# A change to a kernel

A Trainium2 kernel in Tile. Each change is traced through the code before it is run; then its result is given, and at the end why.

## The inputs

From the reference program:

~~~python
D_MODEL = 1024
BATCH = 1
SEQ = 1024
DEPTH = 2
CTX_LEN = 256
GRID_W = 64
N_EVEN = (DEPTH + 1) // 2
N_ODD = DEPTH // 2
A_GROUPS = 4
A_GROUP_DIM = 128
A_WIDTH = A_GROUPS * A_GROUP_DIM
A_CHUNK = 128
B_HEADS = 4
B_HEAD_DIM = 128
B_WIDTH = B_HEADS * B_HEAD_DIM
B_CONV = 3
GDN_CHUNK = 64
AB_SPLITS = (A_WIDTH, 2 * A_WIDTH, 2 * A_WIDTH + 3 * B_WIDTH, 2 * A_WIDTH + 4 * B_WIDTH,
             2 * A_WIDTH + 4 * B_WIDTH + 2 * B_HEADS)
AB_IN = 2 * A_WIDTH + 4 * B_WIDTH + 4 * B_HEADS
AB_MIX = A_WIDTH + B_WIDTH
C_HEADS = 8
C_NOPE = 128
C_ROPE = 64
C_VDIM = 128
C_Q_LORA = 384
C_KV_LORA = 256
C_IN = C_Q_LORA + C_KV_LORA + C_ROPE
Q_BLOCK = 128
ROPE_THETA = 10000.0
D_FF = 2816
FFN_CONV = 3
EPS = 1e-6
kernel_name = 'hybrid_gmlp_gdn_mla_convffn_prefix'
~~~

The reference program's inputs, by name, type and shape:

~~~text
x: float32 [1, 1024, 1024]
c: float32 [1, 1024]
ctx: float32 [1, 256, 1024]
c_ctx: float32 [1024]
ada_w: float32 [2, 1024, 6144]
ada_b: float32 [2, 6144]
norm1_g: float32 [2, 1024]
norm2_g: float32 [2, 1024]
ab_w_in: float32 [1, 1024, 3088]
a_ln_g: float32 [1, 512]
a_ln_b: float32 [1, 512]
a_ws: float32 [1, 4, 128, 128]
a_bs: float32 [1, 4, 128]
b_conv_w: float32 [1, 3, 1536]
b_a_log: float32 [1, 2, 4]
b_dt_bias: float32 [1, 2, 4]
b_norm_g: float32 [1, 128]
ab_w_out: float32 [1, 1024, 1024]
mla_w_in: float32 [1, 1024, 704]
mla_q_norm_g: float32 [1, 384]
mla_kv_norm_g: float32 [1, 256]
mla_w_uq: float32 [1, 384, 1536]
mla_w_ukv: float32 [1, 256, 2048]
mla_w_out: float32 [1, 1024, 1024]
ffn_w_up: float32 [2, 1024, 5632]
ffn_conv_w: float32 [2, 3, 5632]
ffn_w_down: float32 [2, 2816, 1024]
final_g: float32 [1024]
~~~

## The kernel

This version passes the check below. Parts that the changes do not touch are left out, as marked.

~~~python
import math
from contextlib import ExitStack
import concourse.bass as bass
import concourse.tile as tile
from concourse import mybir
F32 = mybir.dt.float32
F32R = mybir.dt.float32r
AF = mybir.ActivationFunctionType
ALU = mybir.AluOpType
AX = mybir.AxisListType
PSUM = bass.MemoryType.PSUM
DRAM = bass.MemoryType.DRAM
P = 128
D = 1024
KD = D // P
SEQ = 1024
CTX = 256
NT = SEQ + CTX
NC = NT // P
# ... lines 20 to 22 left out
NH = 4
CHN = [(0, 256), (256, 512), (768, 512)]
ROUNDS = [[0, 1, 2, 9], [3, 8, 4, 7], [5, 6]]
# ... lines 26 to 28 left out
QLT = 3
KVT = 2
def f(ap):
    return ap.bitcast(F32)
def bc(ap, axis, n):
    a = ap.unsqueeze(axis)
    shape = list(a.shape)
    shape[axis] = n
    return a.broadcast_to(shape)
def drain(*gens):
    for g in gens:
        for _ in g:
            pass
def weave(main, fill, n=1, rest=True):
    for _ in main:
        for _ in range(n):
            next(fill, None)
    if rest:
        drain(fill)
def par(*gens):
    alive = True
    while alive:
        alive = False
        for g, n in gens:
            for _ in range(n):
                if next(g, self_end) is not self_end:
                    alive = True
        yield
self_end = object()
def chain(*gens):
    for g in gens:
        yield from g
class Kern:
    def stream(self, pool, srcs, shape, tag, eng, bufs_raw=2, bufs=2):
        made = {}
        def get(i):
            if i not in made and i < len(srcs):
                made[i] = self.weights(pool, srcs[i], shape, tag, eng, bufs_raw, bufs)
            return made.get(i)
        return get
    def __init__(self, nc, tc, I, out, dbg=None):
        self.nc, self.tc, self.I, self.out, self.dbg = nc, tc, I, out, dbg or {}
# ... lines 71 to 80 left out
    def dump(self, name, ap):
        if name in self.dbg:
            self.nc.sync.dma_start(self.dbg[name], ap)
    def bank(self, name="b"):
        return self.ps.tile([P, 512], F32, tag="b", name=name)
# ... lines 86 to 93 left out
    def split(self, hi, lo, src, eng):
        self.cast(eng, hi, src)
        self.nc.vector.tensor_tensor(lo, src, f(hi), ALU.subtract)
    def mm3(self, ps, ws, xs, first=True, last=True):
        nc = self.nc
        n = len(ws)
        for i, ((wh, wl), (xh, xl)) in enumerate(zip(ws, xs)):
# ... lines 101 to 103 left out
    def weights(self, pool, src, shape, tag, eng, bufs_raw=2, bufs=2):
        nc = self.nc
        raw = pool.tile(shape, F32, tag=tag + "r", name=tag + "r", bufs=bufs_raw)
# ... lines 107 to 111 left out
    def temps(self, pool, tag="n", nsq=3, nt=2, nr=2):
        def get(name):
            t = {"m": "sq", "t": "sq"}.get(name, name)
            b = {"sq": nsq, "r": nr, "h": nt}.get(t, 1)
            return pool.tile([P, 512], F32, tag=tag + t, name=tag + name, bufs=b)
        return get
    def rnorm(self, tmp, xs, cn, d, res):
        nc = self.nc
        g = min(4, len(xs))
        ps = self.bank("nsum")
        last = {i % g: i for i in range(len(xs))}
        for i, x in enumerate(xs):
            sq = tmp("sq")[:, :cn]
# ... lines 125 to 147 left out
    def affine(self, t, k, gs, sh, hi, lo):
        self.nc.scalar.activation(t, t, AF.Identity, scale=gs[:, k:k + 1], bias=sh[:, k:k + 1])
        self.split(hi, lo, t, "pool")
    def mod_h(self, tmp, xs, cn, gs, sh, h):
        nc = self.nc
        res = []
        yield from self.rnorm(tmp, xs, cn, D, res)
        for k, x in enumerate(xs):
# ... lines 156 to 162 stand in the diff
            ps = self.bank("adat")
            for t in range(4):
                nc.tensor.transpose(ps[:, t * P:(t + 1) * P], m[:, t * P:(t + 1) * P], self.ident)
            md = self.mod[l][:, 4 * u:4 * u + 4, :]
            nc.vector.tensor_reduce(md, ps.rearrange("p (t g r) -> p t r g", t=4, g=4)[:, :, 0:2, :],
                                    axis=AX.X, op=ALU.add)
# ... lines 169 to 175 stand in the diff
                finish(*last)
                last = None
            if t == 0:
                m = self.cp.tile([P, 512], F32, tag="adam", name="adam", bufs=1)
            ps = self.bank("ada")[:, :P]
# ... lines 181 to 200 left out
    def ffn(self, l, hv, xv, segs, cs, first, g2, G, fill=None, tail=None):
# ... lines 202 to 205 left out
        with ExitStack() as es:
            wp = es.enter_context(tc.tile_pool(name="ffw", bufs=2))
# ... lines 208 to 260 left out
                raw = wp.tile([P, D], F32, tag="wur", name="wdr", bufs=3)
# ... lines 262 to 272 left out
            for gi, g in enumerate(groups):
# ... lines 274 to 282 left out
                for ci in g:
                    a = up(ci, first if ci == 0 else cs, pump)
                    if ci == g[-1]:
                        drain(prev)
# ... lines 287 to 291 left out
            if fill is not None:
                drain(fill)
            pend = iter(())
            for c0, cn in cs:
# ... lines 296 to 298 left out
                drain(pend)
# ... lines 300 to 302 left out
            drain(pend)
    def carve(self, sp, n):
        a = sp.tile([P, n], F32, tag="raw", name="ca")
        b = sp.tile([P, n], F32, tag="y0", name="cb")
# ... lines 307 to 309 left out
        def get(name):
            if name in cnt:
                cnt[name] += 1
                return a[:, h[cnt[name] % 2]] if name == "sq" else (b, c)[cnt[name] % 2][:, h[1]]
            return {"pt": c[:, h[0]], "m": a[:, h[0]], "t": a[:, h[1]], "r": b[:, h[0]]}[name]
# ... lines 315 to 317 left out
        for s0, sn, _ in segs:
# ... lines 319 to 323 left out
    def proj(self, w, hh, hl, c0, cn):
        ps = self.bank("proj")[:, :cn]
        self.mm3(ps, [(w[0][:, k, :], w[1][:, k, :]) for k in range(KD)],
                 [(hh[:, k, c0:c0 + cn], hl[:, k, c0:c0 + cn]) for k in range(KD)])
        return ps
    def mixer0(self, l0c, gp):
        nc, tc, I, dr = self.nc, self.tc, self.I, self.dr
        hp = tc.alloc_tile_pool(name="h0", bufs=1)
        hh = hp.tile([P, KD, NT], F32R, name="hh")
        hl = hp.tile([P, KD, NT], F32R, name="hl")
# ... lines 334 to 387 stand in the diff
        xs = []
        for c0, cn in CHN:
            x = xp.tile([P, KD, cn], F32, name=f"x0_{c0}")
            nc.sync.dma_start(x, I["x"][:, :, c0:c0 + cn])
            xs.append(x)
        for x, (c0, cn) in zip(xs, CHN):
            res = []
            drain(self.rnorm(tmps, [x[:, k, :] for k in range(KD)], cn, D, res))
            for k in range(KD):
                (nc.gpsimd if k % 3 == 2 else nc.vector).tensor_tensor(x[:, k, :], x[:, k, :], res[0], ALU.mult)
        drain(ada)
        self.consts()
        self.sh1, self.gs1 = self.modv(0, 0), self.gains(0, 1, self.ng[:, 0])
        for x, (c0, cn) in zip(xs, CHN):
            r = 1 if c0 < CTX else 0
            for k in range(KD):
                self.affine(x[:, k, :], k, self.gs1[:, r, :], self.sh1[:, r, :], hh[:, k, c0:c0 + cn],
# ... lines 405 to 411 stand in the diff
                for k in range(KD):
                    q = k % 4
                    nc.tensor.matmul(ps[32 * q:32 * q + 32, :cn], self.wab[:, k, :], f(h[:, k, c0:c0 + cn]),
# ... lines 415 to 424 stand in the diff
            if n == 0:
                get(i + 1)
            evac(ps, c0, cn)
            yield
    def conv_evac(self, ct, raw, y):
        def evac(ps, c0, cn):
            self.nc.scalar.activation(raw[:, c0:c0 + cn], ps, AF.Copy)
            self.nc.scalar.activation(y[:, c0:c0 + cn], ps, AF.Copy, scale=self.bconv[:, ct, 1:2])
        return evac
    def qk(self, get, i0, sp, hh, hl, kq):
        segs = [(0, CTX, 1), (CTX, SEQ, 0)]
        typ = 1 if i0 == 0 else 0
        y = [kq[:, 1 - typ, hd].rearrange("p c i -> p (c i)") for hd in range(NH)]
        ct = [NH * typ + hd for hd in range(NH)]
        room = lambda: sp.tile([P, NT], F32, tag="raw", name="raw")
        def finish(hd, raw):
            self.conv_taps(y[hd], raw, self.bconv[:, ct[hd], :], segs)
            self.act(y[hd], y[hd], AF.Silu)
        if i0 == 0:
            get(0)
            get(1)
            raws = [room(), room()]
            for c0, cn in CHN:
                for hd in range(2):
                    self.conv_evac(ct[hd], raws[hd], y[hd])(self.proj(get(hd), hh, hl, c0, cn), c0, cn)
                    yield
            get(2)
            for hd in range(2):
                finish(hd, raws[hd])
        for hd in range(2 if i0 == 0 else 0, NH):
            raw = room()
            yield from self.products(get, i0 + hd, hh, hl, self.conv_evac(ct[hd], raw, y[hd]))
            finish(hd, raw)
    def vtiles(self, get, i0, sp, hh, hl):
        segs = [(0, CTX, 1), (CTX, SEQ, 0)]
        tok = iter(())
# ... lines 461 to 477 stand in the diff
                nc.gpsimd.tensor_scalar(g, g, self.bng[:, 0:1], 0.0, op0=ALU.mult, op1=ALU.add)
                nc.sync.dma_start(self.dr["sg"][:, ct, c0:c0 + cn], g)
            yield from self.products(get, i0 + ct, hh, hl, evac)
    def l2norm(self, sp, kq, typ):
        nc, dr = self.nc, self.dr
        def finish(hd, ci, cc, sq):
            n = cc * P
            src = kq[:, 1 - typ, hd, ci:ci + cc, :].rearrange("p c i -> p (c i)")
# ... lines 486 to 490 left out
            nc.vector.tensor_scalar(m, ps, sc, EPS * sc, op0=ALU.mult, op1=ALU.add)
            self.rsqrt(r, m, sq)
            nc.gpsimd.tensor_tensor(src, src, r, ALU.mult)
            if ci == 8:
                nc.sync.dma_start(dr["t4"][:, :, 1 - typ, hd, :].rearrange("c p i -> p c i"), kq[:, 1 - typ, hd])
        pend, tok = None, iter(())
        for hd in range(NH):
# ... lines 498 to 518 stand in the diff
            ps = self.bank("tt")
            for c in range(cc):
                nc.tensor.transpose(ps[:, c * P:(c + 1) * P], src[:, ci + c, :], self.ident)
            t = pool.tile([P, 4, P], F32, tag="tok", name="tok")[:, :cc, :]
            nc.scalar.copy(t.rearrange("p c i -> p (c i)"), ps[:, :cc * P])
            nc.sync.dma_start(dst[ci:ci + cc, :, hd, :].rearrange("c p d -> p c d"), t)
            yield
    def gates(self, sp, gp, ab):
        nc, tc, I = self.nc, self.tc, self.I
# ... lines 528 to 534 left out
        self.act(nz, nz, AF.Ln, bias=1.0)
# ... lines 536 to 555 left out
        ps = self.bank("cum")
# ... lines 557 to 573 left out
        ps = self.bank("gct")
# ... lines 575 to 578 left out
    def gdn_load(self, sp, c):
        nc = self.nc
        rb = sp.tile([P, 8, P], F32, tag="rb", name="rb")
        nc.sync.dma_start(rb, self.gcd[c * 8:(c + 1) * 8, :].partition_broadcast(P))
        kq = sp.tile([P, 2, NH, P], F32, tag="kqc", name="kqc")
        nc.sync.dma_start(kq, self.dr["t4"][c, :, 0:2])
        return rb, kq
    def gdn_chunk(self, sp, c, rb, kq):
        nc, dr = self.nc, self.dr
# ... lines 588 to 613 left out
    def gdn_inv(self, bp, r):
        nc, dr = self.nc, self.dr
        chunks = ROUNDS[r]
        half = 16 * len(chunks)
# ... lines 618 to 626 left out
        nt = bp.tile([P, 32, 32], F32, name="nt", tag="nt")
        x = bp.tile([P, 32, 32], F32, name="xb", tag="xb")
        tmp = bp.tile([P, 256 + 16], F32, name="tmp", tag="tmp")
# ... lines 630 to 647 left out
    def block(t, c, d, b):
        for r, rd in enumerate(ROUNDS):
            if c in rd:
                p0 = d * 16 * len(rd) + rd.index(c) * 16 + b * 4
                return t[r, p0:p0 + 4].rearrange("n m c -> m n c")
    def proj_u(self, get, i0, sp, hh, hl):
        nc = self.nc
        for ct in range(4):
            def evac(ps, c0, cn):
                u = sp.tile([P, 512], F32, tag="u", name="u")[:, :cn]
# ... lines 658 to 670 stand in the diff
            rs = sp.tile([P, 1], F32, tag="rs", name="rs")
            nc.vector.bn_stats(st, v)
            nc.vector.bn_aggr(mv, st)
# ... lines 674 to 688 stand in the diff
        for c in range(NC):
            t0 = c * P
            u = sp.tile([P, 4, P], F32, tag="uu", name="uu")
            nc.sync.dma_start(u, dr["u"][:, :, t0:t0 + P])
# ... lines 693 to 702 stand in the diff
            prev = (c, v, u)
            yield
        mix(*prev)
# ... lines 706 to 712 stand in the diff
            d1 = gp.tile([P, 4, 64], F32, name=f"D1{i}")
            nc.gpsimd.memset(e, 0.0)
            nc.gpsimd.memset(d1, 0.0)
            Es.append(e)
            D1s.append(d1)
        chunk = lambda d, s: s if d == 0 else ((1 - s) if s < 2 else 11 - s)
        hsl = [slice(0, 4), slice(4, 8)]
        T = {}
        def loads(s):
# ... lines 722 to 728 stand in the diff
                    bs = slice(32 * b, 32 * b + 32)
                    nc.sync.dma_start(t["E"][bs, hsl[d], bs], self.block(dr["einv"], c, d, b))
                    if b // 2 == d:
                        nc.sync.dma_start(t["D1"][bs, :, 32 * (b % 2):32 * (b % 2) + 32], self.block(dr["dinv"], c, d, b))
                b = 2 - d
                nc.sync.dma_start(t["d2"][32 * b:32 * b + 32], self.block(dr["dinv"], c, d, b))
                nc.sync.dma_start(t["nm"][:, d], dr["na"][c, :, d, 0])
# ... lines 736 to 741 stand in the diff
            for name, b in (("ke", 1), ("kd", 2), ("qg", 2), ("wt", 1)):
                t[name] = sp.tile([P, 8, P], F32, tag=name, name=name, bufs=b)
            mg = self.merge(sp, t)
            next(mg)
# ... lines 746 to 755 left out
            drain(mg)
            yield
            for d in range(2):
                ps = self.bank("wt")
                for h in range(4):
                    i = 4 * d + h
# ... lines 762 to 769 stand in the diff
            t = T.pop(s)
            cs, E, t4 = t["cs"], t["E"], t["t4"]
            nxt = prep(s + 1) if s + 1 < NC else iter(())
            vn = sp.tile([P, 8, P], F32, tag="vn", name="vn", bufs=1)
            Sn = sp.tile([P, 8, P], F32, tag="S", name="S")
            for d in range(2):
                ps = self.bank("vn")
# ... lines 777 to 783 left out
                if d == 0:
                    drain(outs)
                next(nxt, None)
            for d in range(2):
                ps = self.bank("su")
                for h in range(4):
                    i = 4 * d + h
                    hs = slice(h * P, (h + 1) * P)
# ... lines 792 to 803 stand in the diff
                c = cs[d]
                ps = self.bank("oo")
# ... lines 806 to 811 left out
                if any(chunk(1 - d, q) == c for q in range(s)):
                    nc.vector.tensor_tensor(o[:, :, c, :], pv, o[:, :, c, :], ALU.add)
                    done.append(c)
                else:
                    nc.scalar.activation(o[:, :, c, :], pv, AF.Copy)
                next(nxt, None)
            if s + 2 < NC:
                loads(s + 2)
# ... lines 820 to 827 stand in the diff
        E, D1, d2, nm = t["E"], t["D1"], t["d2"], t["nm"]
        mm = lambda ps, l, r: nc.tensor.matmul(ps, l, r, start=True, stop=True, skip_group_check=True)
# ... lines 830 to 872 left out
    def gdn_out(self, sp, o, chunks):
# ... lines 874 to 876 left out
        for c in chunks:
            sq = sp.tile([P, 512], F32, tag="osq", name="osq")
# ... lines 879 to 883 left out
        for c, sq, sg in sqs:
            r = sp.tile([P, 512], F32, tag="osr", name="osr", bufs=1)
            m = sp.tile([P, 512], F32, tag="osm", name="osm", bufs=1)
            ps = self.bank("on")
            nc.tensor.matmul(ps, self.ones, sq, start=True, stop=True)
            nc.vector.tensor_scalar(m, ps, 1.0 / P, EPS, op0=ALU.mult, op1=ALU.add)
# ... lines 890 to 916 stand in the diff
                nc.vector.scalar_tensor_tensor(out=dst, in0=ps, scalar=g1[:, r, ot:ot + 1], in1=dst,
                                               op0=ALU.mult, op1=ALU.add)
                yield
    def mla_in(self, hh, hl, ckh, ckl, krh, krl, cqh, cql):
        nc, tc, I = self.nc, self.tc, self.I
        with ExitStack() as es:
            rp = es.enter_context(tc.tile_pool(name="r1", bufs=1))
            wp = es.enter_context(tc.tile_pool(name="w1", bufs=2))
            sp = es.enter_context(tc.tile_pool(name="s1", bufs=1))
            tmps = self.temps(sp, nr=1)
# ... lines 927 to 929 left out
            pend = iter(())
            get(0)
            get(1)
            for c0, cn in CHN:
                for t in range(KVT):
                    nc.scalar.copy(ckr[:, t, c0:c0 + cn], self.proj(get(t), hh, hl, c0, cn))
                drain(pend)
                pend = self.sub_norm(tmps, [ckr[:, t, c0:c0 + cn] for t in range(KVT)], cn, 256, self.kvg,
                                     lambda t, c0=c0, cn=cn: (ckh[:, t, c0:c0 + cn], ckl[:, t, c0:c0 + cn]))
                next(pend)
            for t in range(QLT):
                for i, (c0, cn) in enumerate(LAT):
# ... lines 942 to 944 left out
                    drain(pend)
                    if t == QLT - 1:
                        pend = self.sub_norm(tmps, [cqr[:, k, c0:c0 + cn] for k in range(QLT)], cn, 384, self.qg_,
                                             lambda k, c0=c0, cn=cn: (cqh[:, k, c0:c0 + cn], cql[:, k, c0:c0 + cn]))
                        next(pend)
            for c0, cn in CHN:
                ps = self.proj(get(5), hh, hl, c0, cn)
                drain(pend)
# ... lines 953 to 976 left out
        nc, tc, I, dr = self.nc, self.tc, self.I, self.dr
# ... lines 978 to 1007 left out
    def attention(self, ckh, ckl, krh, krl, o, fq, release):
        nc, tc, I, dr = self.nc, self.tc, self.I, self.dr
        NK = NT // P
        NQ = SEQ // P
        wp = tc.alloc_tile_pool(name="wat", bufs=1, side="right")
        kp = tc.alloc_tile_pool(name="kat", bufs=2, side="right")
        hd = {}
# ... lines 1015 to 1030 left out
                vs = [[kp.tile([P, NK, P], F32R, tag=f"v{a}", name=f"v{a}", bufs=3) for a in "hl"] for _ in range(2)]
# ... lines 1032 to 1051 left out
        sp = tc.alloc_tile_pool(name="sat", bufs=2, side="right")
# ... lines 1053 to 1094 left out
        for h in range(AH):
# ... lines 1096 to 1112 left out
            drain(nxt)
# ... lines 1114 to 1118 left out
    def out1(self, o, xa, g1, hA, gs2, sh2):
        nc, tc, I = self.nc, self.tc, self.I
        with ExitStack() as es:
# ... lines 1122 to 1146 left out
            drain(pend)
    def run(self):
        nc, tc, I = self.nc, self.tc, self.I
        with ExitStack() as es:
            self.ps = es.enter_context(tc.tile_pool(name="ps", bufs=8, space=PSUM))
            self.dp = es.enter_context(tc.tile_pool(name="dram", bufs=1, space=DRAM))
            cp = self.cp = es.enter_context(tc.tile_pool(name="const", bufs=1))
            l0c = tc.alloc_tile_pool(name="l0c", bufs=1, side="right")
# ... lines 1155 to 1170 left out
            dr = self.dr = dict(t4=dt("t4", [NC, P, 4, NH, P]), na=dt("na", [NC, P, 2, 2, 4, P]),
                                dinv=dt("dinv", [len(ROUNDS), P, 32, 32]), einv=dt("einv", [len(ROUNDS), P, 32, 32]),
                                sg=dt("sg", [P, 4, NT]), u=dt("u", [P, 4, NT]), ya=dt("ya", [P, 4, NT]),
                                xt=dt("xtd", [P, KD, SEQ]), qn=dt("qn", [AH, P, 2, SEQ]), qr=dt("qrd", [AH, P, SEQ]))
            self.gcd = dt("gcd", [NC * 8, P])
            cst2 = l0c.tile([P, 5, P], F32, name="cst2")
            self.tri = [cst2[:, 0, :], cst2[:, 1, :]]
            self.mask = [cst2[:, 2, :], cst2[:, 3, :]]
            self.sel = cst2[:, 4, :16]
# ... lines 1180 to 1255 stand in the diff
            g1, sh2, gs2, g2 = m1["g1"], m1["sh2"], m1["gs2"], m1["g2"]
            ckp = tc.alloc_tile_pool(name="ck", bufs=1)
            ckh = ckp.tile([P, KVT, NT], F32R, name="ckh")
            ckl = ckp.tile([P, KVT, NT], F32R, name="ckl")
            krh = ckp.tile([P, NT], F32R, name="krh")
            krl = ckp.tile([P, NT], F32R, name="krl")
            cqp = tc.alloc_tile_pool(name="cq", bufs=1)
# ... lines 1263 to 1274 left out
            xap = tc.alloc_tile_pool(name="xa2", bufs=1)
            xa = xap.tile([P, KD, SEQ], F32, name="xa2")
# ... lines 1277 to 1281 left out
            hp = tc.alloc_tile_pool(name="hB", bufs=1, side="right")
            hB = [hp.tile([P, KD, 512], F32R, name=f"hB{i}") for i in range(2)]
            with tc.tile_pool(name="n3", bufs=1) as np_:
                drain(self.mod_h(self.temps(np_), [xa[:, k, 512:] for k in range(KD)], 512, gs2[:, 0, :], sh2[:, 0, :],
                                 lambda k: (hB[0][:, k, :], hB[1][:, k, :])))
            hv = lambda k, c0, cn: tuple(t[:, k, c0 % 512:c0 % 512 + cn] for t in (hB if c0 >= 512 else hA))
            xv = lambda k, c0, cn: xa[:, k, c0:c0 + cn]
# ... lines 1289 to 1299 left out
def _tiles(np, w, kd):
    return w.reshape(kd, P, -1, P).transpose(2, 1, 0, 3)
def _cols(np, v):
    a = v.reshape(v.shape[:-1] + (-1, P))
    return np.moveaxis(a, -1, 0)
def _layout(np, i):
    T = lambda a: a.T.reshape(KD, P, -1).transpose(1, 0, 2)
    o = {}
    o["x"] = np.concatenate([T(i["ctx"][0]), T(i["x"][0])], axis=2)
    o["cc"] = np.stack([i["c"][0], i["c_ctx"]]).reshape(2, KD, P).transpose(2, 1, 0)
    o["ada_w"] = np.stack([_tiles(np, i["ada_w"][l], KD) for l in range(2)])
# ... lines 1311 to 1318 stand in the diff
    o["b_conv"] = _cols(np, i["b_conv_w"][0]).transpose(0, 2, 1)
    o["f_conv"] = _cols(np, i["ffn_conv_w"]).transpose(0, 1, 3, 2)
    o["b_norm_g"] = i["b_norm_g"][0][:, None]
# ... lines 1322 to 1328 stand in the diff
    w = i["mla_w_in"][0]
    kr = w[:, 640:704]
    o["w_in1"] = _tiles(np, np.concatenate([w[:, :640], kr, kr], axis=1), KD)
    o["kv_g"] = _cols(np, i["mla_kv_norm_g"][0])
    o["q_g"] = _cols(np, i["mla_q_norm_g"][0])
    w = i["mla_w_uq"][0].reshape(384, AH, 192)
    o["w_uq"] = _tiles(np, np.concatenate([w[:, :, :128].reshape(384, -1), w[:, :, 128:].reshape(384, -1)], axis=1), QLT)
# ... lines 1336 to 1351 left out
    inv = np.float32(10000.0) ** (-np.arange(16, dtype=np.float32) / np.float32(16))
# ... lines 1353 to 1355 left out
    return {k: np.ascontiguousarray(v, dtype=np.float32) for k, v in o.items()}
def kernel(**inputs):
    import numpy as np
    import concourse.bacc as bacc
    from concourse.bass_utils import run_bass_kernel_spmd
    arrays = _layout(np, {k: np.asarray(v) for k, v in inputs.items()})
# ... lines 1362 to 1368 stand in the diff
~~~

## The check

Each version is built for the chip and then run in the instruction-level simulator with its race detector on. The run must end, and the outputs must be finite and agree with the reference within bounds. A version can fail by a data race, a semaphore race, a deadlock, NaN or inf, wrong values, a read of memory that it has not written, or a refusal by the build. The simulator fills memory that was never written with NaN and refuses most reads of bytes that still belong to an earlier tile. Tile gives a tile its slot at its first write; tiles of one tag take their slots in the order in which the code first writes them, while other ready work may be reordered; a deadlock over slots is found when the kernel is built.

## Change 1, to the kernel above

~~~diff
--- before.py
+++ after.py
@@ -156,7 +156,7 @@
             t = tmp("h")[:, :cn]
             (nc.gpsimd if k % 3 == 2 else nc.vector).tensor_tensor(t, x, res[0], ALU.mult)
             self.affine(t, k, gs, sh, *h(k))
-    def ada(self, pool, tag, l, tiles):
+    def ada(self, pool, tag, l, tiles, bufs):
         nc = self.nc
         last, m = None, None
         def finish(u, m):
@@ -169,7 +169,11 @@
             nc.vector.tensor_tensor(md, md, bc(self.adab[:, l, 4 * u:4 * u + 4], 2, 2), ALU.add)
         for i in tiles:
             t = i % 4
-            w = pool.tile([P, KD, P], F32, tag=tag, name="adaw", bufs=3)
+            if bufs:
+                w = pool.tile([P, KD, P], F32, tag=tag, name="adaw", bufs=bufs)
+            else:
+                a, b, dt = (("wir", 3, F32), ("wih", 2, F32R), ("wil", 2, F32R))[i % 7 % 3]
+                w = f(pool.tile([P, KD, P], dt, tag=a, name="adaw", bufs=b))
             nc.sync.dma_start(w, self.I["ada_w"][l, i])
             yield
             if last is not None:
@@ -334,54 +338,83 @@
         ab = gp.tile([P, NC, 16], F32, name="ab")
         wp = tc.alloc_tile_pool(name="qkvw", bufs=2)
         with tc.tile_pool(name="x0", bufs=1, side="right") as xp:
-            self.norm0(xp, hh, hl, self.ada(wp, "wir", 0, range(16)))
+            self.norm0(xp, hh, hl, self.ada(wp, "", 0, range(16), 0))
         self.dump("h", hh.bitcast(F32))
-        order = [4, 5, 6, 7, 0, 1, 2, 3] + list(range(8, 20))
+        order = [4, 5, 6, 7, 0, 1, 2, 3, 8, 9, 10, 11, 16, 17, 18, 19, 12, 13, 14, 15]
         get = self.stream(wp, [I["w_t"][ct] for ct in order], [P, KD, P], "wi", "pool", 3)
         kqp = tc.alloc_tile_pool(name="kq", bufs=1, side="right")
         kq = kqp.tile([P, 2, NH, NC, P], F32, name="kq")
-        ada = self.ada(wp, "wir", 0, range(16, 48))
+        ada = self.ada(wp, "wir", 0, range(16, 48), 3)
         with tc.tile_pool(name="qkvs", bufs=2) as sp:
-            weave(self.qk(get, 0, sp, hh, hl, kq), ada, 2, False)
             def side():
-                self.alphabeta(sp, hh, hl, ab)
-                yield
+                for _ in range(5):
+                    yield
+                yield from self.alphabeta(sp, hh, hl, ab)
                 yield from self.gates(sp, gp, ab)
+                for _ in range(3):
+                    yield
                 yield from self.l2norm(sp, kq, 1)
-            weave(self.qk(get, 4, sp, hh, hl, kq), par((ada, 2), (side(), 2)))
-            weave(self.vtiles(get, 8, sp, hh, hl), par((ada, 2), (self.l2norm(sp, kq, 0), 1)))
+                yield from self.l2norm(sp, kq, 0)
+            sd = side()
+            weave(self.qk(get, 0, sp, hh, hl, kq), par((ada, 2), (sd, 1)), 1, False)
+            weave(self.qk(get, 4, sp, hh, hl, kq), par((ada, 2), (sd, 1)), 1, False)
+            weave(self.vtiles(get, 8, sp, hh, hl), par((ada, 2), (sd, 1)))
         self.dump("ab", ab)
         kqp.release()
-        bp = tc.alloc_tile_pool(name="ginv", bufs=1, side="right")
+        bp = tc.alloc_tile_pool(name="ginv", bufs=1)
+        ug = tc.alloc_tile_pool(name="ug", bufs=2)
         invs = [self.gdn_inv(bp, r) for r in range(len(ROUNDS))]
-        rp = tc.alloc_tile_pool(name="wvr", bufs=1, side="right")
-        wvr = rp.tile([P, KD, 512], F32, name="wvr")
         with tc.tile_pool(name="gpre", bufs=2) as sp:
-            nc.sync.dma_start(wvr, I["w_v"])
             def chunks():
-                load = None
-                for r, rd in enumerate(ROUNDS):
-                    for c in rd:
-                        nxt = self.gdn_load(sp, c)
-                        yield
-                        if load is not None:
-                            self.gdn_chunk(sp, *load)
-                            if c == rd[0]:
-                                next(invs[r - 1])
-                            yield
-                        load = (c, *nxt)
-                self.gdn_chunk(sp, *load)
-                next(invs[-1])
-            weave(chain(self.gate(get, 12, sp, hh, hl), self.proj_u(get, 16, sp, hh, hl)), chunks())
-        wp.release()
+                seq = [(r, c) for r, rd in enumerate(ROUNDS) for c in rd]
+                load, done = [self.gdn_load(sp, seq[0][1])], None
+                yield
+                yield
+                for i, (r, c) in enumerate(seq):
+                    if i + 1 < NC:
+                        load.append(self.gdn_load(sp, seq[i + 1][1]))
+                    self.gdn_chunk(sp, c, *load.pop(0))
+                    if done is not None:
+                        next(invs[done])
+                    done = r if c == ROUNDS[r][-1] else None
+                    yield
+                next(invs[done])
+            weave(self.proj_u(get, 12, ug, hh, hl), chunks())
         self.dump("t4", dr["t4"])
         inv = chain(*invs)
-        with tc.tile_pool(name="gmv", bufs=2) as wp:
-            weave(self.spatial(wp, wp, hh, hl, wvr), inv, 1, False)
-        rp.release()
+        with tc.tile_pool(name="gmv", bufs=2) as sp:
+            wv = [sp.tile([P, KD, 512], F32R, name=f"wv{a}", bufs=1) for a in "hl"]
+            weave(self.gate(get, 16, range(2), ug, hh, hl), chain(self.spatial_weights(wp, wv), inv), 1, False)
+            weave(self.spatial(sp, hh, hl, *wv), inv, 1, False)
+        l0c.release()
+        self.wo = tc.alloc_tile_pool(name="wo0", bufs=2, side="right")
+        self.wo_get = self.stream(self.wo, [I["w_out0"][0, ot] for ot in range(KD)], [P, 4, P], "wo", "pool")
+        self.yp = tc.alloc_tile_pool(name="y0", bufs=1, side="right")
+        yh = self.yp.tile([P, 4, NT], F32R, name="yah")
+        yl = self.yp.tile([P, 4, NT], F32R, name="yal")
+        def ya():
+            for c0 in range(0, NT, 256):
+                t = self.yp.tile([P, 4, 256], F32, tag="yr", name="yr", bufs=2)
+                nc.sync.dma_start(t, dr["ya"][:, :, c0:c0 + 256])
+                yield
+                self.split_y(yh[:, :, c0:c0 + 256], yl[:, :, c0:c0 + 256], t)
+            self.wo_get(0)
+        weave(self.gate(get, 16, range(2, 4), ug, hh, hl), par((inv, 2), (ya(), 1)))
+        ug.release()
+        bp.release()
+        wp.release()
         hp.release()
         self.dump("ya", dr["ya"])
-        return inv, bp
+        return yh, yl
+    def split_y(self, yh, yl, src):
+        for k in range(4):
+            self.split(yh[:, k, :], yl[:, k, :], src[:, k, :], "act")
+    def spatial_weights(self, wp, wv):
+        for t in range(4):
+            raw = wp.tile([P, KD, P], F32, tag="wir", name="wvr", bufs=3)
+            self.nc.sync.dma_start(raw, self.I["w_t"][20 + t])
+            self.split(wv[0][:, :, t * P:(t + 1) * P], wv[1][:, :, t * P:(t + 1) * P], raw, "act")
+            yield
     def norm0(self, xp, hh, hl, ada):
         nc, I = self.nc, self.I
         tmps = self.temps(xp)
@@ -405,7 +438,7 @@
                             hl[:, k, c0:c0 + cn])
     def alphabeta(self, sp, hh, hl, ab):
         nc = self.nc
-        abt = sp.tile([P, NT], F32, tag="raw", name="abt")
+        abt = sp.tile([P, NT], F32, tag="abt", name="abt", bufs=1)
         for c0, cn in CHN:
             ps = self.bank("ab")
             for a, h in enumerate((hh, hl)):
@@ -415,10 +448,12 @@
                                      start=a == 0 and k < 4, stop=a == 1 and k >= 4, tile_position=(0, 32 * q),
                                      skip_group_check=True)
             nc.scalar.copy(abt[:, c0:c0 + cn], ps[:, :cn])
+        yield
         ps = self.bank("abt")
         for c in range(NC):
             nc.tensor.matmul(ps[:, c * 16:(c + 1) * 16], abt[:, c * P:(c + 1) * P], self.sel, start=True, stop=True)
         nc.vector.tensor_copy(ab.rearrange("p c r -> p (c r)"), ps[:, :NC * 16])
+        yield
     def products(self, get, i, hh, hl, evac):
         for n, (c0, cn) in enumerate(CHN):
             ps = self.proj(get(i), hh, hl, c0, cn)
@@ -461,17 +496,18 @@
         for hd in range(NH):
             ct = 2 * NH + hd
             raw, y = [sp.tile([P, NT], F32, tag=t, name=t) for t in ("raw", "y")]
-            for _ in self.products(get, i0 + hd, hh, hl, self.conv_evac(ct, raw, y)):
-                next(tok, None)
+            for i, _ in enumerate(self.products(get, i0 + hd, hh, hl, self.conv_evac(ct, raw, y))):
+                if i:
+                    next(tok, None)
                 yield
             drain(tok)
             self.conv_taps(y, raw, self.bconv[:, ct, :], segs)
             self.act(y, y, AF.Silu)
             tok = self.to_tok(sp, y.rearrange("p (c i) -> p c i", c=NC), self.dr["t4"][:, :, 3], hd)
         drain(tok)
-    def gate(self, get, i0, sp, hh, hl):
-        nc = self.nc
-        for ct in range(4):
+    def gate(self, get, i0, cts, sp, hh, hl):
+        nc = self.nc
+        for ct in cts:
             def evac(ps, c0, cn):
                 g = sp.tile([P, 512], F32, tag="u", name="gate")[:, :cn]
                 self.act(g, ps, AF.Silu)
@@ -498,21 +534,22 @@
             for ci, cc in ((0, 4), (4, 4), (8, 2)):
                 sq = sp.tile([P, 512], F32, tag="sq", name="sq")[:, :cc * P]
                 src = kq[:, 1 - typ, hd, ci:ci + cc, :].rearrange("p c i -> p (c i)")
-                nc.gpsimd.tensor_tensor(sq, src, src, ALU.mult)
+                nc.scalar.activation(sq, src, AF.Square)
                 if pend is not None:
                     finish(*pend)
+                    if ci > 0:
+                        next(tok, None)
                     if pend[1] == 8 and typ == 1:
                         drain(tok)
                         tok = self.to_tok(sp, kq[:, 0, pend[0]], dr["t4"][:, :, 2], pend[0])
-                    elif ci > 0:
-                        next(tok, None)
                 pend = (hd, ci, cc, sq)
                 yield
         finish(*pend)
         drain(tok)
         if typ == 1:
             yield
-            drain(self.to_tok(sp, kq[:, 0, NH - 1], dr["t4"][:, :, 2], NH - 1))
+            yield
+            yield from self.to_tok(sp, kq[:, 0, NH - 1], dr["t4"][:, :, 2], NH - 1)
     def to_tok(self, pool, src, dst, hd):
         nc = self.nc
         for ci, cc in ((0, 4), (4, 4), (8, 2)):
@@ -658,13 +695,14 @@
                 nc.scalar.copy(u, ps)
                 nc.sync.dma_start(self.dr["u"][:, ct, c0:c0 + cn], u)
             yield from self.products(get, i0 + ct, hh, hl, evac)
-    def spatial(self, wp, sp, hh, hl, raw):
+    def spatial(self, sp, hh, hl, wv, wl):
         nc, I, dr = self.nc, self.I, self.dr
-        wv = wp.tile([P, KD, 512], F32R, tag="wvh", name="wvh", bufs=1)
-        wl = wp.tile([P, KD, 512], F32R, tag="wvl", name="wvl", bufs=1)
-        for k in range(KD):
-            self.split(wv[:, k, :], wl[:, k, :], raw[:, k, :], "act")
-        yield
+        ps = self.bank("lnb")
+        for g in range(4):
+            nc.tensor.matmul(ps[:, g * P:(g + 1) * P], self.lnb[:, g * P:(g + 1) * P], self.wst[:, g, :],
+                             start=True, stop=True)
+        bias = self.bsb
+        nc.vector.tensor_tensor(bias, ps.rearrange("p (g i) -> p g i", g=4), bias, ALU.add)
         def tail(c, v):
             st = sp.tile([P, 6], F32, tag="st", name="st")
             mv = sp.tile([P, 2], F32, tag="mv", name="mv")
@@ -674,15 +712,15 @@
             nc.vector.tensor_scalar(rs, mv[:, 1:2], EPS, None, op0=ALU.add)
             nc.gpsimd.tensor_tensor(rs, rs, self.mhalf, ALU.pow)
             nc.vector.tensor_scalar(v, v, mv[:, 0:1], rs, op0=ALU.subtract, op1=ALU.mult)
-            nc.gpsimd.tensor_tensor(v, v, self.lng, ALU.mult)
-            nc.gpsimd.tensor_tensor(v, v, self.lnb, ALU.add)
         def mix(c, v, u):
             ps = self.bank("mix")
             for g in range(4):
                 nc.tensor.matmul(ps[:, g * P:(g + 1) * P], v[:, g * P:(g + 1) * P], self.wst[:, g, :],
                                  start=True, stop=True)
             s = sp.tile([P, 4, P], F32, tag="ss", name="ss")
-            nc.vector.tensor_tensor(s, ps.rearrange("p (g i) -> p g i", g=4), self.bsb, ALU.add)
+            for g in range(4):
+                nc.vector.scalar_tensor_tensor(out=s[:, g, :], in0=ps[:, g * P:(g + 1) * P], scalar=self.lng[:, g:g + 1],
+                                               in1=bias[:, g, :], op0=ALU.mult, op1=ALU.add)
             nc.gpsimd.tensor_tensor(u, s, u, ALU.mult)
             nc.sync.dma_start(dr["ya"][:, :, c * P:(c + 1) * P], u)
         prev = None
@@ -693,10 +731,10 @@
             ps = self.bank("av")
             self.mm3(ps, [(hh[:, k, t0:t0 + P], hl[:, k, t0:t0 + P]) for k in range(KD)],
                      [(wv[:, k, :], wl[:, k, :]) for k in range(KD)])
-            yield
             v = sp.tile([P, 512], F32, tag="av", name="av")
             self.act(u, u, AF.Gelu)
             self.act(v, ps, AF.Gelu)
+            yield
             tail(c, v)
             if prev is not None:
                 mix(*prev)
@@ -706,7 +744,7 @@
     def gdn_scan(self, o):
         nc, tc, dr = self.nc, self.tc, self.dr
         gp = tc.alloc_tile_pool(name="scan1", bufs=1)
-        sp = tc.alloc_tile_pool(name="scan", bufs=2)
+        lp = tc.alloc_tile_pool(name="scan2", bufs=2)
         Es, D1s = [], []
         for i in range(2):
             e = gp.tile([P, 8, P], F32, name=f"E{i}")
@@ -722,7 +760,7 @@
             t = T[s] = dict(E=Es[s % 2], D1=D1s[s % 2], cs=[chunk(0, s), chunk(1, s)])
             for name, shape in (("nm", [P, 2, 4, P]), ("at", [P, 2, 4, P]), ("t4", [P, 2, 3, 4, P]), ("rb", [P, 8, P]),
                                 ("d2", [P, 4, 32])):
-                t[name] = sp.tile(shape, F32, tag=name, name=name)
+                t[name] = lp.tile(shape, F32, tag=name, name=name)
             for d in range(2):
                 c = t["cs"][d]
                 for b in range(4):
@@ -736,6 +774,10 @@
                 nc.sync.dma_start(t["t4"][:, d], dr["t4"][c, :, 1:4])
                 nc.sync.dma_start(t["rb"][:, hsl[d], :], self.gcd[c * 8 + 4 * d:c * 8 + 4 * d + 4, :].partition_broadcast(P))
                 nc.sync.dma_start(t["at"][:, d], dr["na"][c, :, d, 1])
+        loads(0)
+        loads(1)
+        yield
+        sp = tc.alloc_tile_pool(name="scan", bufs=2)
         def prep(s):
             t = T[s]
             cs, t4 = t["cs"], t["t4"]
@@ -762,8 +804,6 @@
                     nc.tensor.matmul(ps[:, h * P:(h + 1) * P], t["ke"][:, i, :], t["E"][:, i, :], start=True, stop=True)
                 nc.scalar.activation(t["wt"][:, hsl[d], :].rearrange("p h i -> p (h i)"), ps, AF.Copy, scale=-1.0)
             yield
-        loads(0)
-        loads(1)
         drain(prep(0))
         S, outs = None, iter(())
         for s in range(NC):
@@ -792,12 +832,14 @@
                     nc.tensor.matmul(ps[:, hs], t["kd"][:, i, :], vn[:, i, :], start=True, stop=True)
                 if s == 0:
                     nc.vector.tensor_copy(Sn[:, hsl[d], :].rearrange("p h i -> p (h i)"), ps)
-                else:
+                elif s + 1 < NC:
                     for h in range(4):
                         i = 4 * d + h
                         nc.vector.scalar_tensor_tensor(out=Sn[:, i, :], in0=S[:, i, :],
                                                        scalar=self.ge[:, cs[d], i:i + 1], in1=ps[:, h * P:(h + 1) * P],
                                                        op0=ALU.mult, op1=ALU.add)
+                if s + 2 == NC:
+                    yield
             next(nxt, None)
             done = []
             for d in range(2):
@@ -820,8 +862,10 @@
             outs = self.gdn_out(sp, o, done)
             next(outs, None)
             S = Sn
+        yield
         drain(outs)
         sp.release()
+        lp.release()
         gp.release()
     def merge(self, sp, t):
         nc = self.nc
@@ -890,27 +934,16 @@
             self.rsqrt(r, m, sq)
             nc.vector.tensor_tensor(o[:, :, c, :], o[:, :, c, :], v(r), ALU.mult)
             nc.gpsimd.tensor_tensor(o[:, :, c, :], o[:, :, c, :], sg, ALU.mult)
-    def out0(self, wp, yp, xa, y, half, g1, chunks):
-        nc, I = self.nc, self.I
-        n = sum(cn for _, cn in chunks)
-        yh = yp.tile([P, 4, n], F32R, tag="yh", name="yh")
-        yl = yp.tile([P, 4, n], F32R, tag="yl", name="yl")
-        get = self.stream(wp, [I["w_out0"][half, ot] for ot in range(KD)], [P, 4, P], "wo", "pool", 3)
-        get(0)
-        off, pos = 0, []
-        for c0, cn in chunks:
-            src = y(c0, cn)
-            for k in range(4):
-                self.split(yh[:, k, off:off + cn], yl[:, k, off:off + cn], src[:, k, :], "act")
-            pos.append((c0, cn, off))
-            off += cn
+    def out0(self, get, ys, xa, g1):
+        nc = self.nc
         for ot in range(KD):
             w = get(ot)
-            for n, (c0, cn, off) in enumerate(pos):
+            for n, (c0, yh, yl) in enumerate(ys):
+                cn = yh.shape[2]
                 r = 1 if c0 < CTX else 0
                 ps = self.bank("wo")[:, :cn]
                 self.mm3(ps, [(w[0][:, k, :], w[1][:, k, :]) for k in range(4)],
-                         [(yh[:, k, off:off + cn], yl[:, k, off:off + cn]) for k in range(4)])
+                         [(yh[:, k, :], yl[:, k, :]) for k in range(4)])
                 if n == 0:
                     get(ot + 1)
                 dst = xa[:, ot, c0:c0 + cn]
@@ -1180,76 +1213,88 @@
             self.wab = l0c.tile([P, KD, 32], F32, name="wab")
             self.bconv = l0c.tile([P, 12, 3], F32, name="bconv")
             self.fconv = cp.tile([P, 2, 2 * FT, 3], F32, name="fconv")
-            self.bng = l0c.tile([P, 1], F32, name="bng")
+            self.bng = cp.tile([P, 1], F32, name="bng")
             self.kvg = cp.tile([P, KVT], F32, name="kvg")
             self.qg_ = cp.tile([P, QLT], F32, name="qgain")
             self.gpar = l0c.tile([P, 2, 8], F32, name="gpar")
             self.wst = l0c.tile([P, 4, P], F32, name="wst")
             self.bsb = l0c.tile([P, 4, P], F32, name="bsb")
-            self.lng = l0c.tile([P, 512], F32, name="lng")
+            self.lng = l0c.tile([P, 4], F32, name="lng")
             self.lnb = l0c.tile([P, 512], F32, name="lnb")
             def consts():
                 for t, src in ((self.bconv, I["b_conv"]), (self.bng, I["b_norm_g"]), (cst2, I["cst"][:, 2:7]),
                                (self.wab, I["w_ab"]), (self.gpar, I["gpar"].partition_broadcast(P)),
                                (self.fconv, I["f_conv"]), (self.kvg, I["kv_g"]), (self.qg_, I["q_g"]),
                                (self.wst, I["a_ws"]), (self.bsb, I["a_bs"].partition_broadcast(P)),
-                               (self.lng, I["a_ln"][0].partition_broadcast(P)),
-                               (self.lnb, I["a_ln"][1].partition_broadcast(P))):
+                               (self.lng, I["a_ln_g"]), (self.lnb, I["a_ln_b"].partition_broadcast(P))):
                     nc.sync.dma_start(t, src)
             self.consts = consts
             cseg, lseg = (0, CTX, 1), (CTX, SEQ, 0)
-            inv, bp = self.mixer0(l0c, cp)
+            yah, yal = self.mixer0(l0c, cp)
             g1, sh2, gs2, g2 = self.modv(0, 2), self.modv(0, 3), self.gains(0, 4, ng[:, 1]), self.modv(0, 5)
             xap = tc.alloc_tile_pool(name="xa", bufs=1)
             xa = xap.tile([P, KD, NT], F32, name="xa")
+            for c0, cn in CHN:
+                nc.sync.dma_start(xa[:, :, c0:c0 + cn], I["x"][:, :, c0:c0 + cn])
+            op = tc.alloc_tile_pool(name="yb", bufs=1)
+            o = op.tile([P, NH, NC, P], F32, name="o")
+            yb = o.rearrange("p h c i -> p h (c i)")
+            scan = self.gdn_scan(o)
+            next(scan)
+            drain(self.out0(self.wo_get, [(c0, yah[:, :, c0:c0 + cn], yal[:, :, c0:c0 + cn]) for c0, cn in CHN], xa, g1))
+            self.yp.release()
+            self.wo.release()
+            def half1(pool):
+                def get(c0, cn):
+                    yh = pool.tile([P, 4, cn], F32R, name=f"ybh{c0}", tag=f"ybh{cn}", bufs=512 // cn)
+                    yl = pool.tile([P, 4, cn], F32R, name=f"ybl{c0}", tag=f"ybl{cn}", bufs=512 // cn)
+                    self.split_y(yh, yl, yb[:, :, c0:c0 + cn])
+                    return c0, yh, yl
+                return get
+            wout = lambda pool: self.stream(pool, [I["w_out0"][1, ot] for ot in range(KD)] * 2, [P, 4, P], "wo", "pool")
+            next(scan)
             with ExitStack() as es2:
-                yp = es2.enter_context(tc.tile_pool(name="y0", bufs=1))
-                wp = es2.enter_context(tc.tile_pool(name="wo0", bufs=2))
-                def ya(c0, cn):
-                    t = yp.tile([P, 4, 512], F32, tag="yr", name="yr", bufs=2)[:, :, :cn]
-                    nc.sync.dma_start(t, dr["ya"][:, :, c0:c0 + cn])
-                    nc.sync.dma_start(xa[:, :, c0:c0 + cn], I["x"][:, :, c0:c0 + cn])
-                    return t
-                weave(self.out0(wp, yp, xa, ya, 0, g1, CHN), inv, 1)
-            bp.release()
-            l0c.release()
-            CHB = [[(0, 256), (512, 512)], [(256, 256), (1024, 256)]]
-            with tc.tile_pool(name="yb", bufs=1) as op:
-                o = op.tile([P, NH, NC, P], F32, name="o")
-                self.gdn_scan(o)
-                yb = o.rearrange("p h c i -> p h (c i)")
-                self.dump("yb", yb)
-                hp = tc.alloc_tile_pool(name="h", bufs=1, side="right")
-                hh = hp.tile([P, KD, NT], F32R, name="hh1")
-                hl = hp.tile([P, KD, NT], F32R, name="hl1")
-                hv = lambda k, c0, cn: (hh[:, k, c0:c0 + cn], hl[:, k, c0:c0 + cn])
-                xv = lambda k, c0, cn: xa[:, k, c0:c0 + cn]
-                def norm(tmp, c0, cn, gs, sh):
-                    r = 1 if c0 < CTX else 0
-                    return self.mod_h(tmp, [xv(k, c0, cn) for k in range(KD)], cn, gs[:, r, :], sh[:, r, :],
-                                      lambda k: hv(k, c0, cn))
-                with ExitStack() as es2:
-                    yp = es2.enter_context(tc.tile_pool(name="y0b", bufs=1))
-                    wp = es2.enter_context(tc.tile_pool(name="wo0b", bufs=2))
-                    np_ = es2.enter_context(tc.tile_pool(name="n0b", bufs=1))
-                    tmps = self.temps(np_, nsq=3, nr=1, nt=2)
-                    pend = iter(())
-                    for cl in CHB:
-                        weave(self.out0(wp, yp, xa, lambda c0, cn: yb[:, :, c0:c0 + cn], 1, g1, cl), pend)
-                        pend = chain(*(norm(tmps, c0, cn, gs2, sh2) for c0, cn in cl))
-                    drain(pend)
+                yp = es2.enter_context(tc.tile_pool(name="y0a", bufs=1, side="right"))
+                wp = es2.enter_context(tc.tile_pool(name="wo0a", bufs=2, side="right"))
+                get = wout(wp)
+                get(0)
+                y = half1(yp)(0, CTX)
+                next(scan)
+                drain(self.out0(get, [y], xa, g1))
+                drain(scan)
+            self.dump("yb", yb)
+            CHB = [(0, 256), (512, 512), (256, 256), (1024, 256)]
+            hp = tc.alloc_tile_pool(name="h", bufs=1, side="right")
+            hh = hp.tile([P, KD, NT], F32R, name="hh1")
+            hl = hp.tile([P, KD, NT], F32R, name="hl1")
+            hv = lambda k, c0, cn: (hh[:, k, c0:c0 + cn], hl[:, k, c0:c0 + cn])
+            xv = lambda k, c0, cn: xa[:, k, c0:c0 + cn]
+            def norm(tmp, c0, cn, gs, sh):
+                r = 1 if c0 < CTX else 0
+                return self.mod_h(tmp, [xv(k, c0, cn) for k in range(KD)], cn, gs[:, r, :], sh[:, r, :],
+                                  lambda k: hv(k, c0, cn))
+            with ExitStack() as es2:
+                yp = es2.enter_context(tc.tile_pool(name="y0b", bufs=1))
+                wp = es2.enter_context(tc.tile_pool(name="wo0b", bufs=2))
+                np_ = es2.enter_context(tc.tile_pool(name="n0b", bufs=1))
+                tmps = self.temps(np_, nsq=3, nr=1, nt=2)
+                get, y = wout(wp), half1(yp)
+                weave(self.out0(get, [y(512, 512)], xa, g1), norm(tmps, 0, CTX, gs2, sh2))
+                weave(self.out0(lambda i: get(KD + i), [y(256, 256), y(1024, 256)], xa, g1), norm(tmps, 512, 512, gs2, sh2))
+                drain(norm(tmps, 256, 256, gs2, sh2), norm(tmps, 1024, 256, gs2, sh2))
+            op.release()
             self.dump("x0", xa[:, :, CTX:])
             self.dump("c0", xa[:, :, :CTX])
             m1 = {}
             def ada1():
-                yield from self.ada(self.ffw, "wur", 1, range(48))
+                yield from self.ada(self.ffw, "wur", 1, range(48), 3)
                 m1.update(sh1=self.modv(1, 0), gs1=self.gains(1, 1, ng[:, 2]), g1=self.modv(1, 2), sh2=self.modv(1, 3),
                           gs2=self.gains(1, 4, ng[:, 3]), g2=self.modv(1, 5))
             def tail0(tmp, c0, cn):
                 yield from norm(tmp, c0, cn, m1["gs1"], m1["sh1"])
                 if c0 >= CTX:
                     nc.sync.dma_start(dr["xt"][:, :, c0 - CTX:c0 - CTX + cn], xa[:, :, c0:c0 + cn])
-            self.ffn(0, hv, xv, [cseg, lseg], CHN, CHB[0] + CHB[1], g2, 1, ada1(), tail0)
+            self.ffn(0, hv, xv, [cseg, lseg], CHN, CHB, g2, 1, ada1(), tail0)
             self.dump("x1", xa[:, :, CTX:])
             self.dump("c1", xa[:, :, :CTX])
             xap.release()
@@ -1311,8 +1356,7 @@
     o["ada_b"] = _cols(np, i["ada_b"])
     o["norm_g"] = _cols(np, np.stack([i["norm1_g"][0], i["norm2_g"][0], i["norm1_g"][1], i["norm2_g"][1], i["final_g"]]))
     w = i["ab_w_in"][0]
-    o["w_t"] = _tiles(np, np.concatenate([w[:, 1024:3072], w[:, :512]], axis=1), KD)
-    o["w_v"] = w[:, 512:1024].reshape(KD, P, 512).transpose(1, 0, 2)
+    o["w_t"] = _tiles(np, np.concatenate([w[:, 1024:3072], w[:, :1024]], axis=1), KD)
     wab = np.zeros((D, 32), np.float32)
     wab[:, :16] = w[:, 3072:]
     o["w_ab"] = wab.reshape(KD, P, 32).transpose(1, 0, 2)
@@ -1322,7 +1366,8 @@
     o["gpar"] = np.stack([i["b_a_log"][0].reshape(8), i["b_dt_bias"][0].reshape(8)])
     o["a_ws"] = i["a_ws"][0].transpose(2, 0, 1)
     o["a_bs"] = i["a_bs"][0]
-    o["a_ln"] = np.stack([i["a_ln_g"][0], i["a_ln_b"][0]])
+    o["a_ln_g"] = _cols(np, i["a_ln_g"][0])
+    o["a_ln_b"] = i["a_ln_b"][0]
     o["w_out0"] = np.stack([_tiles(np, i["ab_w_out"][0][h * 512:(h + 1) * 512], 4) for h in range(2)])
     o["w_up"] = np.stack([_tiles(np, i["ffn_w_up"][l], KD) for l in range(2)])
     o["w_down"] = i["ffn_w_down"].reshape(2, FT, P, D)
@@ -1362,7 +1407,7 @@
     nc = bacc.Bacc("TRN2", target_bir_lowering=False, num_devices=1)
     aps = {k: nc.dram_tensor("in_" + k, v.shape, F32, kind="ExternalInput").ap() for k, v in arrays.items()}
     out = nc.dram_tensor("out", (P, KD, SEQ), F32, kind="ExternalOutput").ap()
-    with tile.TileContext(nc) as tc:
+    with tile.TileContext(nc, schedule_with_timeline_sim=True) as tc:
         Kern(nc, tc, aps, out).run()
     r = run_bass_kernel_spmd(nc, [{"in_" + k: v for k, v in arrays.items()}], core_ids=[0])
     return np.ascontiguousarray(r.results[0]["out"].transpose(2, 1, 0).reshape(1, SEQ, D))
~~~

### Trace

1. Hunks in order.
- `ada`: new `bufs`; with 0 it rotates over tags `wir` (3), `wih` (2), `wil` (2).
- `mixer0`: new weight order; `side()` yields more; `ginv` moves to the left; new pools `ug`, `wo0` and `y0`; weaves reshaped; `split_y` and `spatial_weights` are new.
- `alphabeta`: own tag `abt`, and it becomes a generator.
- `vtiles`, `gate`, `l2norm`: pacing, a `cts` argument, Square on ScalarE.
- `spatial`: LayerNorm gain and bias folded past the matmul.
- `gdn_scan`: pool `scan2` for loads, generator yields, last state update skipped.
- `out0`: takes ready halves. `run`: new order; `bng` goes to `cp`, `lng` becomes [P, 4].
- `_layout`: `w_t` gets 24 tiles, `a_ln` is split. `kernel`: timeline scheduling.

2. `ada` tags. `i % 7 % 3` gives 0,1,2,0,1,2,0, so seven tiles use wir ×3, wih ×2 and wil ×2, which matches the slot counts. Each is [P, KD, P] of 4-byte elements, and `f(...)` makes the DMA destination F32. The second call passes 3 and takes the `wir` branch. Sound.

3. Weight order. `w[:, 1024:3072]` gives tiles 0..15 and `w[:, :1024]` gives 16..23. Positions 12..15 are tiles 16..19 (columns 0..511, u), read by `proj_u(get, 12, ...)`. Positions 16..19 are tiles 12..15, read by `gate(get, 16, ...)`. `spatial_weights` reads 20..23, columns 512..1023, formerly `w_v`. `get(20)` returns None at the tail and is not used. The mapping holds.

4. Can `side()` leave work undone? The first two weaves use `rest=False` over a fresh `par(...)`. `par` advances its members with `next(g, self_end)`, so dropping the `par` object leaves `ada` and `sd` suspended and alive. The third weave has the default `rest=True` and drains both. Nothing is lost.

5. `chunks()`. `load` starts with chunk 0. At i=0 chunk 1 is appended and chunk 0 popped; at i=3 `done` becomes 0; at i=4 `next(invs[0])` runs; at i=8 `next(invs[1])`; after i=9 `next(invs[2])`. Each inversion generator is therefore advanced once, to its first yield. The arithmetic lies in left-out lines.

6. Folding in `spatial`. Before: sum over tokens of (v·g+b)·W. Now `scalar=self.lng[:, g:g + 1]` scales each channel partition of the product and `lnb`ᵀ·`wst` supplies b·ΣW, added into `bsb` once. `a_ln_g` through `_cols` is [128, 4]. Each matmul covers 128 columns of one bank. One PSUM input per VectorE instruction is legal. Algebra agrees.

7. The weave around `gate` and the inversions:
`inv = chain(*invs)`
`weave(self.gate(get, 16, range(2), ug, hh, hl), chain(self.spatial_weights(wp, wv), inv), 1, False)`
`products` yields once for each of the 3 entries in `CHN`, so `gate` over two tiles yields 6 times, and the fill gets 6 `next` calls.
Calls 1..4 run t=0..3 of `spatial_weights`, so all 512 columns of `wv` are traced. Call 5 ends `spatial_weights` and enters `inv`. Call 6 takes another step of it.
Now the outer `chain` is suspended inside `yield from g` with g = `inv`.

8. What happens to `inv` when that weave returns? With `rest=False`, `drain(fill)` is skipped. The outer chain object was a temporary held only by `weave`'s parameter, so it is destroyed on return. Destroying a suspended Python generator closes it, and closing one that stands in `yield from sub` closes `sub` first. So `inv` is closed, and with it the member of `invs` it was standing in. This differs from step 4, where `next` separates the levels. Holding the name `inv` does not help: it then names a finished generator.

9. Could all the inversion work have been traced by call 6? Each of three generators still had its remainder to trace. That would need at most two further yields in total across the rounds. The number of yields in `gdn_inv` is in left-out lines. The old code paced it over the 10 yields of `spatial` and 24 of `out0`, and the new code plans 10 more steps plus two per yield in the last weave, which points to many.

10. Consequence. `weave(self.spatial(...), inv, 1, False)` calls `next(inv, None)`, which returns None. `par((inv, 2), (ya(), 1))` gets `self_end` from it. No exception appears. The rest of round 0, and rounds 1 and 2 beyond their first step, are never emitted, including stores to `dr["einv"]` and `dr["dinv"]` that come there.

11. Who reads those bytes? `loads(0)` takes chunks 0 and 1, `loads(1)` the same; both are in round 0. Later `loads(s)` reach chunks 2..9, rounds 1 and 2 among them, through
`nc.sync.dma_start(t["E"][bs, hsl[d], bs], self.block(dr["einv"], c, d, b))`. These are DRAM tiles of this kernel with no other printed writer. The regions of rounds 1 and 2 at least stay unwritten, so the load reads unwritten memory.

12. Scan order. Yields of `gdn_scan`: after loads, after s=8 d=0, after s=8 d=1, and after the loop. `run` calls `next` three times and then drains. Chunks 0 and 1 of `o` are complete at s=1 and normalised by the drain at s=2, so `half1(yp)(0, CTX)` reads finished data. At s=9 `Sn` is not written, and no later trip reads it. Closed by `elif s + 1 < NC`.

13. Pools. Left side: h0, qkvw, ginv, ug are released as ug, bp, wp, hp. Right side: l0c is released before `wo0` and `y0` open; `yp` and then `wo` follow in reverse. `bng`, read by the late `gate`, was moved to `cp`. Whether the hidden inversion lines use an `l0c` constant is not visible. Space totals cannot be formed from the printed lines.

14. Ranking. The closed `inv` is fixed at trace time and independent of schedule. Its first visible effect is the scan's load of inverse blocks that nobody wrote. NaN further on would be the same fault seen later. The remaining doubt is the hidden yield count. The forecast is a read of memory never written.

Verdict before the run: it reads memory that it has not written, or goes out of bounds (chance of passing: 12 in 100).

### Result

The version produced NaN or inf.

~~~text
NonfiniteError: einv_84 has 4096 nan elements, 100%
~~~

## Trying a fix

Step 8 found it: the discarded outer `chain` closes `inv`. `einv_84` is step 11's `dr["einv"]`; 4096 is one `block`, 4 by 32 by 32, wholly unwritten. A repair must leave `inv` suspended. Mending `chain` itself covers every nesting.

~~~diff
--- before.py
+++ after.py
@@ -58,5 +58,6 @@
 def chain(*gens):
     for g in gens:
-        yield from g
+        for _ in g:
+            yield
 class Kern:
     def stream(self, pool, srcs, shape, tag, eng, bufs_raw=2, bufs=2):
~~~

A `for` loop does not close its iterator when the outer generator is destroyed, and `inv` and `invs` still hold theirs. `spatial` therefore resumes `inv`, and the last weave drains it before `bp.release()`. The inversions' later steps now appear for the first time after `l0c.release()`; a hidden constant read there, or a space or slot conflict, could still fail. The earlier build reached the simulator, which speaks for the space totals. Chance of passing: 80 in 100.

The patched version passed the check.

The passing run confirms that keeping `inv` suspended cures the fault; the patched version was not run on a chip. It gives up nothing of the change. The run does not show how far `inv` has run when `spatial` ends. "covers every nesting" holds only for `chain`: a direct `yield from` still closes its member. "appear for the first time after `l0c.release()`" is false: the weave around `spatial` calls `next(inv, None)` 20 times before that release. "must leave `inv` suspended" is too strict: draining `inv` in the first `gate` weave would also emit every step, without the later pacing (not run).

## Why change 1 failed

The deciding rule is Python's generator closing, and the nesting that it acts on is printed: destroying a generator suspended in `yield from` closes the one below, while a `for` loop only drops a reference. Before the change `inv` itself was passed to `weave`, with no temporary wrapper, so the same `yield from` was harmless. A chip would be harmed too: the stores are absent from the program, so the scan would use leftover DRAM contents (not run).

The trace in hindsight. The cause was right, but the outcome was forecast as a read of unwritten memory, while the check reported the NaN found there. Steps 7 and 8 decided it.

Step 9 has two false counts. "the 10 yields of `spatial`" is 21 in the old code (one before the loop, two in each of 10 trips), and "plans 10 more steps" is 20 in the new code.

Step 9 rested on left-out lines of `gdn_inv`, as did step 10 on where its stores stand. The result and the passing patched version settle that doubt: `einv` stores were lost. They do not show which round.

To carry over. When a generator is wrapped in a temporary generator that delegates to it with `yield from`, as `chain` did here, and the wrapper is handed to a consumer that may stop early, check whether dropping the wrapper closes a generator that later code means to resume.
